# A change to a kernel

A Trainium2 kernel in raw Bass. Each change is traced through the code before it is run; then its result is given, and at the end why.

## The inputs

From the reference program:

~~~python
D_MODEL = 2048
BATCH = 1
SEQ = 256
DEPTH = 2
CHUNK = 64
N_META = 16
N_MIXERS = 2
N_MLA = (DEPTH + N_MIXERS - 1) // N_MIXERS
N_LRU = DEPTH // N_MIXERS
MLA_HEADS = 16
Q_LORA = 512
KV_LORA = 512
QK_NOPE = 128
QK_ROPE = 64
V_HEAD = 128
ROPE_THETA = 10000.0
Q_BLOCK = 128
D_RNN = D_MODEL
RNN_BLOCKS = 16
RNN_BW = D_RNN // RNN_BLOCKS
CONV_W = 4
LRU_C = 8.0
D_FF = -(-8 * D_MODEL // (3 * 256)) * 256
RMS_EPS = 1e-6
NEG_BIG = -1e30
HEAD_DIM = 64
HALF_DIM = HEAD_DIM // 2
N_MIXERS_2 = 4
N_HEADS_PER_MIXER = 8
MIX_WIDTH = N_MIXERS_2 * N_HEADS_PER_MIXER * HEAD_DIM
IN_COLS = 4 * MIX_WIDTH + N_HEADS_PER_MIXER
N_QK_NORMED = 3
DILATED_SEGMENTS = ((128, 1), (512, 4), (2048, 16))
MOBA_BLOCK = 256
MOBA_TOPK = 3
MOBA_Q_CHUNK = 64
NEG = -1e30
SCALE = HEAD_DIM ** -0.5
_drawn_inputs = setup_inputs
def setup_inputs(seed=0):
    out = dict(first_inputs(seed))
    for name, value in second_inputs(seed + 1).items():
        if name != "x":
            out[name + "_2"] = value
    return out
def setup_inputs(seed=0):
    import zlib
    import numpy as np
    out = dict(_drawn_inputs(seed))
    spreads = {}
    factors = {'norm_mix': 4.079,
     'mla_q_norm': 8.0,
     'mla_kv_norm': 8.0,
     'lru_b_gate_a': 8.0,
     'lru_b_gate_x': 8.0,
     'norm_gain_2': 4.891,
     'q_norm_gain_2': 8.0,
     'k_norm_gain_2': 8.0}
    for name, (base, spread) in spreads.items():
        noise = np.random.default_rng([zlib.crc32(name.encode()), seed]).standard_normal(out[name].shape)
        drawn = base * np.exp(spread * noise) if base else spread * noise
        out[name] = __import__('jax').numpy.asarray(drawn.astype(out[name].dtype))
    for name, factor in factors.items():
        out[name] = (out[name] * factor).astype(out[name].dtype)
    return out
~~~

## The kernel

This version passes the check below. Parts that the changes do not touch are left out, as marked.

~~~python
from contextlib import ExitStack
import concourse.bass as bass
import numpy as np
from concourse import mybir
F32 = mybir.dt.float32
F32R = mybir.dt.float32r
ALU = mybir.AluOpType
ACT = mybir.ActivationFunctionType
X = mybir.AxisListType.X
P = 128
D = 2048
KD = D // P
# ... lines 13 to 33 left out
MIX = 2048
SCALE2 = HD ** -0.5
RAW = 4
SLOT = 11 * 256
PASS_SLOTS = 4
PAIRS = HEADS // 2
UQ = 2 * QK
QT = ((0, 0, 80), (80, 128, 208), (144, 384, 272))
MS = 656
def vector_columns():
    sizes = [("norm_mix", 2 * KD), ("norm_ffn", 2 * KD), ("norm_final", KD), ("q_norm", NC_LORA),
             ("kv_norm", NC_LORA), ("conv_w", CONV * KD), ("conv_b", KD), ("b_ga", KD), ("b_gx", KD),
             ("lam", KD), ("norm_2", 2 * KD), ("qg2", 6), ("kg2", 6), ("fb2", 16)]
    at, n = {}, 0
    for name, size in sizes:
        at[name] = n
        n += size
    return at, n
def table_columns():
    sizes = [("ident", P), ("ones", P), ("pairs", P), ("swap", P), ("cos", T), ("sin", T),
             ("mla_mask", MS), ("dil_mask", 384), ("causal", 384), ("stick", 384),
             ("after", P), ("upto8", P), ("ones8", P)]
    at, n = {}, 0
    for name, size in sizes:
        at[name] = (n, n + size)
        n += size
    return at, n
def constant_tables():
    at, n = table_columns()
    out = np.zeros((P, n), np.float32)
    p = np.arange(P)
    def put(name, value):
        out[:, at[name][0]:at[name][1]] = value
    put("ident", np.eye(P))
    put("ones", 1.0)
    put("pairs", p[:, None] // HD == p[None, :] // HD)
    put("swap", p[:, None] == (p[None, :] // HD) * HD + (p[None, :] % HD + HD // 2) % HD)
    inv = np.float32(1.0) / (np.float32(10000.0) ** (np.arange(0, HD, 2, dtype=np.float32) / np.float32(HD)))
    ang = np.arange(T, dtype=np.float32)[:, None] * inv[None, :].astype(np.float32)
    row = p % HD % (HD // 2)
    sign = np.where(p % HD < HD // 2, -1.0, 1.0)
    put("cos", np.cos(ang).T[row])
    put("sin", np.sin(ang).T[row] * sign[:, None])
    chunk = np.where(np.arange(T) < META, 0, 1 + (np.arange(T) - META) // CHUNK)
    masks = np.zeros((P, MS), np.float32)
    for q0, at_key, keys in QT:
        masks[:, at_key:at_key + keys] = np.where(chunk[None, :keys] <= chunk[np.minimum(q0 + p, T - 1)][:, None], 0.0, NEG)
    put("mla_mask", masks)
    def two_tiles(f):
        return np.concatenate([f(p[:, None], p[None, :]), f(P + p[:, None], np.arange(2 * P)[None, :])], 1)
    def dilated(q, k):
        d = q - k
        count = ((d >= 0) & (d <= 128)) * 1 + ((d >= 0) & (d % 4 == 0)) + ((d >= 0) & (d % 16 == 0))
        return np.where(count > 0, np.log(np.maximum(count, 1)), NEG)
    put("dil_mask", two_tiles(dilated))
    put("causal", two_tiles(lambda q, k: np.where(k <= q, 0.0, NEG)))
    k = p[:, None]
    put("stick", np.concatenate([k < np.arange(2 * P)[None, :], k < p[None, :]], 1))
    put("after", p[:, None] > p[None, :])
# ... lines 93 to 99 stand in the diff
    with ExitStack() as ctx:
        sems = {}
        def sem(name):
            sems[name] = ctx.enter_context(nc.semaphore(name))
            return sems[name]
        def sb(name, shape, dt=F32, stack=ctx):
            return stack.enter_context(nc.sbuf_tensor(name, shape, dt))
        h = sb("h", [P, KD, T])
        x_hi = sb("x_hi", [P, KD, T], F32R)
        x_lo = sb("x_lo", [P, KD, T], F32R)
        raw = sb("raw", [P, RAW, SLOT])
        w_hi = sb("w_hi", [P, 2, SLOT], F32R)
        w_lo = sb("w_lo", [P, 2, SLOT], F32R)
        tab = sb("tab", [P, NT])
        vec = sb("vec", [P, NV])
        sq = sb("sq", [P, 2, 2, T])
        acc = sb("acc", [P, 2, T])
        rstd = sb("rstd", [P, T])
        ones = sb("ones", [P, P])
        xn = sb("xn", [P, 4, T])
        with ExitStack() as s:
            c_hi = sb("c_hi", [P, 2 * NC_LORA, T], F32R, s)
            c_lo = sb("c_lo", [P, 2 * NC_LORA, T], F32R, s)
            cr = sb("cr", [P, 2 * NC_LORA, T], F32, s)
            kr_raw = sb("kr_raw", [P, T], F32, s)
            kr = sb("kr", [P, T], F32, s)
            rmix = sb("rmix", [P, T], F32, s)
            eps_r = sb("eps_r", [P, T], F32, s)
            mean_eps = sb("mean_eps", [P, T], F32, s)
            qn = sb("qn", [P, 2, T], F32, s)
            qr_raw = sb("qr_raw", [P, T], F32, s)
            qr = sb("qr", [P, T], F32, s)
            kn = sb("kn", [P, 2, T], F32, s)
            vT = sb("vT", [P, 2, T], F32, s)
            vv = sb("vv", [P, 4, 3, VH], F32, s)
            r1 = sb("r1", [P, T], F32, s)
            r2 = sb("r2", [P, T], F32, s)
            ms = sb("ms", [P, 2, MS], F32, s)
            mpt = sb("mpt", [P, 2, 528], F32, s)
            mstat = sb("mstat", [P, 3, 2, 3], F32, s)
        with ExitStack() as s:
            hid_hi = sb("hid_hi", [P, KH, T], F32R, s)
            hid_lo = sb("hid_lo", [P, KH, T], F32R, s)
            sil = sb("sil", [P, 2, T], F32, s)
            gated = sb("gated", [P, 2, T], F32, s)
        with ExitStack() as s:
            yb = sb("yb", [P, KD, SEQ], F32, s)
            xb = sb("xb", [P, 4, T + CONV - 1], F32, s)
            xc = sb("xc", [P, 4, T], F32, s)
            xc_hi = sb("xc_hi", [P, 4, T], F32R, s)
            xc_lo = sb("xc_lo", [P, 4, T], F32R, s)
            lr = sb("lr", [P, 4, T], F32, s)
            li = sb("li", [P, 4, T], F32, s)
            la = sb("la", [P, 4, T], F32, s)
            lb = sb("lb", [P, 4, T], F32, s)
            lt = sb("lt", [P, 4, T], F32, s)
            lvec = sb("lvec", [P, 6, KD], F32, s)
        with ExitStack() as s:
            yT = sb("yT", [P, KD, SEQ], F32, s)
            qk = sb("qk", [P, 4, SEQ], F32, s)
            t1 = sb("t1", [P, 4, SEQ], F32, s)
            t2 = sb("t2", [P, 4, SEQ], F32, s)
            head_hl = sb("head_hl", [P, 2, 4, SEQ], F32R, s)
            pairs_r = sb("pairs_r", [P, P], F32R, s)
            v2 = sb("v2", [P, 2, SEQ], F32, s)
            s2 = sb("s2", [P, 4, 384], F32, s)
            p2 = sb("p2", [P, 4, 384], F32, s)
            g2 = sb("g2", [P, 2, SEQ], F32, s)
            st2 = sb("st2", [P, 3, 8], F32, s)
            lf = sb("lf", [P, 3, 16], F32, s)
            lf_wide = sb("lf_wide", [P, 2, P], F32, s)
            cum_hi = sb("cum_hi", [P, SEQ], F32R, s)
            cum_lo = sb("cum_lo", [P, SEQ], F32R, s)
            sel_r = sb("sel_r", [P, 8], F32R, s)
            acc_gained = xn[:, 0:2, 0:SEQ]
            r_final = xn[:, 0, 0:SEQ]
            eps_r2 = xn[:, 2, 0:SEQ]
            r_tok = sb("r_tok", [P, 2, 8], F32, s)
            cq = xn[:, 2, SEQ:SEQ + 16].rearrange("p (a b) -> p a b", a=2)
        ps = ctx.enter_context(nc.psum_tensor("ps", [P, 8, 512], F32))
        def tb(name, rows=slice(0, P)):
            a, b = TC[name]
            return tab[rows, a:b]
        def vc(name, i=0, n=1):
            if isinstance(i, int):
                return vec[:, VC[name] + i:VC[name] + i + n]
            return vec[:, bass.ds(VC[name] + i, n)]
        landed = [sem(f"landed{i}") for i in range(RAW)]
        first_in = sem("first_in")
        hi_half = sem("hi_half")
        lo_half = sem("lo_half")
        slot_half = sem("slot_half")
        rmix_made = sem("rmix_made")
        eps_added = sem("eps_added")
        eps_r_made = sem("eps_r_made")
        hi_made = sem("hi_made")
        lo_made = sem("lo_made")
        slot_done = sem("slot_done")
        pair_free = [sem("pair0_free"), sem("pair1_free")]
        tables_in = sem("tables_in")
# ... lines 200 to 205 stand in the diff
        acc_folded = sem("acc_folded")
        ln_made = sem("ln_made")
        rstd_made = sem("rstd_made")
        xn_made = sem("xn_made")
        xhi_made = sem("xhi_made")
        x_ready = sem("x_ready")
        sp_hi = sem("sp_hi")
        sp_ready = sem("sp_ready")
        ahead_hi = sem("ahead_hi")
        ahead_ready = sem("ahead_ready")
        pads_made = sem("pads_made")
        kr_rot = sem("kr_rot")
        kr_part = sem("kr_part")
        kr_made = sem("kr_made")
        q_done = sem("q_done")
        qn_out = sem("qn_out")
        qr_out = sem("qr_out")
        q_swapped = sem("q_swapped")
        r1_made = sem("r1_made")
        qr_made = sem("qr_made")
        r2_made = sem("r2_made")
        k_done = sem("k_done")
        v_done = sem("v_done")
        kn_out = sem("kn_out")
        vt_out = sem("vt_out")
        v_turned = sem("v_turned")
        vv_out = sem("vv_out")
        ms_made = sem("ms_made")
        ms_masked = sem("ms_masked")
        ms_max = sem("ms_max")
        ms_exp = sem("ms_exp")
        ms_rec = sem("ms_rec")
        mp_made = sem("mp_made")
        mpt_made = sem("mpt_made")
        mpt_out = sem("mpt_out")
        mo_made = sem("mo_made")
        mo_hi = sem("mo_hi")
        mo_ready = sem("mo_ready")
        sil_made = sem("sil_made")
        gated_made = sem("gated_made")
        hidhi_made = sem("hidhi_made")
        hid_ready = sem("hid_ready")
        lam_abs = sem("lam_abs")
        lam_exp = sem("lam_exp")
        r_chain = sem("r_chain")
        lvec_chain = sem("lvec_chain")
        pad_made = sem("pad_made")
        gelu_made = sem("gelu_made")
        conv_step = sem("conv_step")
        xch_made = sem("xch_made")
        xc_ready = sem("xc_ready")
        g_done = sem("g_done")
        sig_made = sem("sig_made")
        abt_made = sem("abt_made")
# ... lines 260 to 312 left out
        def after(place, turns, slots=4, blocks=1):
# ... lines 314 to 317 left out
        FT = FH // 256
        FFN = [after(WO, 4), None]
# ... lines 320 to 323 left out
        B2 = after(FFN[1], 2 * (FT + 4))
        UNITS = 8
        LT = 2 * UNITS + 4
# ... lines 327 to 337 left out
        N_Q = N_MIX0.next(KD, scaled=False)
        N_KV = N_Q.next(NC_LORA)
        N_FFN0 = N_KV.next(NC_LORA)
        N_MIX1 = N_FFN0.next(KD, scaled=False)
        N_FFN1 = N_MIX1.next(KD, scaled=False)
        N_FIN = N_FFN1.next(KD, scaled=False)
        N_GAINED = N_FIN.next(KD, scaled=False)
        N_NEXT = N_GAINED.next(KD, False, False)
# ... lines 346 to 357 left out
        def cols(w, k0, kn, col, n=256):
            v = w.rearrange("(k p) n -> p k n", p=P)[:, k0:k0 + kn, :]
            return v[:, :, col:col + n] if isinstance(col, int) else v[:, :, bass.ds(col, n)]
        def slot_view(t, i, kn, n):
            return t[:, i, 0:kn * n].rearrange("p (k n) -> p k n", k=kn)
        def pieces(n, width, half):
            if n in VF_SLOTS:
# ... lines 365 to 367 left out
            r, hi, lo = raw[:, n % RAW, w], w_hi[:, n % 2, w], w_lo[:, n % 2, w]
            if n == HEAD.n - 1:
                k = KD // 2
                r = raw[:, n % RAW, half * k * ROPE:(half + 1) * k * ROPE].rearrange("p (k c) -> p k c", k=k)
# ... lines 372 to 387 left out
        VF = 256 + 8
        WVF = 8 * VF
        VF_SLOTS = (B2.n + 4, B2.n + 6)
        def first_part(width):
            return {W8: 4 * 256, W11: 4 * 256, WG: 4 * 256, WVF: 4 * VF, 4 * UQ: 2 * UQ}[width]
        block = ctx.enter_context(nc.Block())
        @block.sync
        def _(sp):
            def load(n, rn, src, kn, width, first=False):
                if not first:
                    sp.wait_ge(lo_made, n - RAW + 1 + 4 * rn)
                sp.dma_start(slot_view(raw, n % RAW, kn, width), src).then_inc(landed[n % RAW], 16)
            def latents(t):
                for i in range(4):
                    load(4 * t + i, 0, cols(mla_w_in, 8 * (i // 2), 8, 512 * t + 256 * (i % 2)), 8, 256)
            xv = xT.rearrange("(k p) t -> p k t", p=P)
            def tokens_in(i):
                sp.dma_start(h[:, 4 * i:4 * i + 4, :], xv[:, 4 * i:4 * i + 4, :]).then_inc(x_in[i], 16)
            tokens_in(0)
            sp.dma_start(vec[:], vecs).then_inc(vecs_in, 16)
            sp.dma_start(slot_view(raw, 0, 8, 256)[:, 0:4, :], cols(mla_w_in, 0, 4, 0)).then_inc(first_in, 16)
            sp.dma_start(slot_view(raw, 0, 8, 256)[:, 4:8, :], cols(mla_w_in, 4, 4, 0)).then_inc(landed[0], 16)
            tokens_in(1)
            load(1, 0, cols(mla_w_in, 0, 8, 256), 8, 256, True)
            tokens_in(2)
            load(2, 0, cols(mla_w_in, 8, 8, 0), 8, 256, True)
            tokens_in(3)
            load(3, 0, cols(mla_w_in, 8, 8, 256), 8, 256, True)
            sp.dma_start(tab[:], tables).then_inc(tables_in, 16)
            latents(1)
            load(8, 0, cols(mla_w_in, 0, KD, Q_LORA + KV_LORA, ROPE), KD, ROPE)
            def pair_slots(i, r):
                load(HEAD.n + 2 * i, r, cols(mla_w_uq, 0, 4, (2 * r + i) * UQ, UQ), 4, UQ)
                load(HEAD.n + 2 * i + 1, r, cols(mla_w_ukv, 0, 4, (2 * r + i) * 512, 512), 4, 512)
            def exchange(hs):
                sp.wait_ge(qr_out, hs + 1)
                if hs == 0:
                    sp.wait_ge(kr_made, 1)
                else:
                    sp.wait_ge(qr_made, hs)
                for a in range(4):
                    sp.dma_start(r2[32 * a:32 * a + 32, :],
                                 qr_raw[32 * (a ^ 1):32 * (a ^ 1) + 32, :]).then_inc(q_swapped, 16)
            def square_slots(place, w, r, i):
                load(place.n + i, r, cols(w, 8 * (i // 2), 8, 512 * r + 256 * (i % 2)), 8, 256)
            def square(place, w, begin=0):
                with sp.Fori(begin, 4) as r:
                    for i in range(4):
                        square_slots(place, w, r, i)
            pair_slots(0, 0)
            pair_slots(1, 0)
            pair_slots(0, 1)
            exchange(0)
            pair_slots(1, 1)
            exchange(1)
            for r in range(2, PAIRS // 2):
                for i in range(2):
                    pair_slots(i, r)
                    exchange(2 * (r - 1) + i)
            def ffn(f):
                for half in range(2):
                    with sp.Fori(0, FT) as r:
                        for i in range(4):
                            load(up_place(f, half).n + i, r,
                                 cols(ffn_w_gu[f], 8 * (i // 2), 8, FF * (i % 2) + FH * half + 256 * r), 8, 256)
                    with sp.Fori(0, 4) as r:
                        for i in range(4):
                            load(down_place(f, half).n + i, r,
                                 cols(ffn_w_down[f], KH * half + 11 * (i // 2), 11, 512 * r + 256 * (i % 2)), 11, 256)
            for i in range(4):
                square_slots(WO, mla_w_o, 0, i)
                if i % 2 == 1:
                    exchange(PAIRS - 2 + i // 2)
            square(WO, mla_w_o, 1)
            ffn(0)
            with sp.Fori(0, 4) as r:
                for part in range(2):
                    for i in range(4 - 2 * part):
                        load(LRU.n + 4 * part + i, LRT * r,
                             cols(lru_w_in, 8 * (i // 2), 8, D * part + 512 * r + 256 * (i % 2)), 8, 256)
                for x in range(2):
                    load(LRU.n + 6 + x, LRT * r,
                         lru_y_gates[:, bass.ds(2 * r + x, 1), :], 1, WG)
            for half in range(2):
                for i in range(4):
                    load(LWO.n + 4 * half + i, 0, cols(lru_w_o, 8 * half, 8, 256 * i), 8, 256)
# ... lines 474 to 488 stand in the diff
                sp.wait_ge(y2_made, before(u, ROTATED) + 1 + PER_LAYER[ROTATED] * layer)
                for a in range(4):
                    sp.dma_start(t2[32 * a:32 * a + 32, :, :],
                                 qk[32 * (a ^ 1):32 * (a ^ 1) + 32, :, :]).then_inc(halves_swapped, 16)
            for layer in range(2):
                unit_slots(layer, 0, 0)
                unit_slots(layer, 0, 1)
                for u in range(1, UNITS):
                    for part in range(2):
                        unit_slots(layer, u, part)
                with sp.Fori(0, 4) as r:
                    for i in range(4):
                        k0 = KD * layer + 8 * (i // 2)
                        load(B2.n + 8 * UNITS + i, r + LT * layer,
                             wo2[:, k0:k0 + 8, bass.ds(512 * r + 256 * (i % 2), 256)], 8, 256)
            end = after(B2, 2 * LT)
            out_k = outT.rearrange("(k p) t -> p k t", p=P)
            for r in range(4):
                for x in range(2):
                    sp.wait_ge(pair_free[x], end.p[x] - 3 + r)
                    two = slice(4 * r + 2 * x, 4 * r + 2 * x + 2)
                    sp.dma_start(out_k[:, two, :], h[:, two, META:T]).then_inc(out_done, 16)
            sp.wait_ge(out_done, 8 * 16)
        @block.tensor
        def _(pe):
            def use_slot(n, rn, kn, width, k0, a_hi, a_lo, outs, first, last, moving_weights=False, at_chunk=None,
                         more=None, ahead=None):
                hi, lo = slot_view(w_hi, n % 2, kn, width), slot_view(w_lo, n % 2, kn, width)
                half = 4 if kn == 11 else kn // 2
                for k in range(kn):
                    if k == 0:
                        pe.wait_ge(lo_half, n + 1 + 4 * rn)
                    if k == half:
                        mm.then_inc(slot_half, 1)
                        pe.wait_ge(lo_made, n + 1 + 4 * rn)
                    if at_chunk is not None:
                        at_chunk(k0 + k)
                    x_of = (a_hi[:, k0 + k, :], a_lo[:, k0 + k, :])
                    if ahead is not None and k0 + k < 4:
                        x_of = (ahead[:, 0, k, :], ahead[:, 1, k, :])
                    for out, c in outs:
                        for i, (w, x) in enumerate(((hi, x_of[0]), (hi, x_of[1]), (lo, x_of[0]))):
                            l, r = (x[:, c], w[:, k, :]) if moving_weights else (w[:, k, c], x)
                            mm = pe.matmul(out, l, r, start=first and k == 0 and i == 0,
                                           stop=last and k == kn - 1 and i == 2)
                if more:
                    mm = more()
                mm.then_inc(slot_done, 1)
            def bank(b, n=T, rows=slice(0, P)):
                return ps[rows, b, 0:n]
            def pair_wait(x, count):
                if not isinstance(count, int) or count > 0:
                    pe.wait_ge(pair_free[x], count)
# ... lines 542 to 574 left out
            def latent_squares(k):
                if k == KD // 2:
                    sum_squares(N_KV, 2, T, 5)
            use_slot(8, 0, KD, P, 0, xh, xl, [(bank(7), slice(0, P))], True, True, at_chunk=latent_squares)
# ... lines 579 to 586 left out
            def project(hs, r, begins=False):
                n = HEAD.n + 2 * hs
                w = slot_view(w_hi, n % 2, 4, UQ), slot_view(w_lo, n % 2, 4, UQ)
# ... lines 590 to 595 left out
                pe.wait_ge(lo_made, n + 1 + 4 * r)
# ... lines 597 to 605 left out
                w = slot_view(w_hi, n % 2, 4, 512), slot_view(w_lo, n % 2, 4, 512)
# ... lines 607 to 614 left out
                pe.wait_ge(lo_made, n + 1 + 4 * r)
# ... lines 616 to 697 left out
            def last_pair(k):
                if k == KD - 5:
                    values(PAIRS - 1, 0, (5, 7))
                if k == KD - 2:
                    pe.wait_ge(mo_ready, HEADS)
                if k == KD - 1:
# ... lines 704 to 760 left out
            for layer in range(2):
# ... lines 762 to 815 left out
                def both_parts(table, first_bank):
                    for x in range(2):
                        for part in range(2):
                            mm = pe.matmul(ps[:, first_bank + x, :], table[:],
                                           head_hl[:, part, 2 * x:2 * x + 2, :].rearrange("p a t -> p (a t)"),
                                           start=part == 0, stop=part == 1)
# ... lines 822 to 829 left out
                rl = LT * layer
# ... lines 831 to 833 left out
                for u in range(UNITS):
                    place = after(B2, 2 * u)
# ... lines 836 to 849 left out
                        pe.matmul(ps[:, 7, 24:32], tb("upto8"), lf[:, 2, 8:16], start=False, stop=True)
                        pe.matmul(ps[:, 7, 256:384], lf_wide[:, 0, :], tb("upto8"), start=True, stop=True)
                        pe.matmul(ps[:, 7, 384:512], lf_wide[:, 0, :], tb("ones8"), start=True, stop=False)
                        pe.matmul(ps[:, 7, 384:512], lf_wide[:, 1, :], tb("upto8"), start=False,
                                  stop=True).then_inc(cq_summed, 1)
                    def behind_first(u=u):
                        if u > 0:
                            values2(u - 1)
                        else:
                            turn_factors()
                        head_squares(u)
                    behind = {0: behind_first}
                    if u == 1:
                        behind[1] = sum_forget
                    turn(after(place, 1), rl, rl, 8, xh2, xl2, SEQ, behind=behind, values=True,
                         value_cols=VF if u == 0 else 256)
                    scores2(u)
                out_place = after(B2, 2 * UNITS)
                def result_split(k):
                    if k % 2 == 0:
                        if k < 4:
                            pe.wait_ge(ahead_ready, 2 * layer + k // 2 + 1)
                        else:
                            pe.wait_ge(sp_ready, 8 + 6 * layer + k // 2 - 1)
                def late_half(x, chunks):
                    n = out_place.n + 2 + x
                    hi, lo = slot_view(w_hi, n % 2, 8, 256), slot_view(w_lo, n % 2, 8, 256)
                    for k in chunks:
                        if k in (8, 12):
                            pe.wait_ge((lo_half, lo_made)[k // 12], n + 1 + 4 * rl)
                        if x == 1 and k == 11:
                            values2(UNITS - 1)
                        if x == 0:
                            result_split(k)
                        for m in range(2):
                            for i, (w, a) in enumerate(((hi, xh2), (hi, xl2), (lo, xh2))):
                                mm = pe.matmul(bank(2 * x + m, SEQ), w[:, k - 8, P * m:P * m + P], a[:, k, :], start=False,
                                               stop=k == KD - 1 and i == 2)
                        if k == 11:
                            mm.then_inc(slot_half, 1)
                    return mm
                for x in range(2):
                    pair_wait(x, out_place.p[x] + rl)
                    use_slot(out_place.n + x, rl, 8, 256, 0, xh2, xl2,
                             [(bank(2 * x + m, SEQ), slice(P * m, P * m + P)) for m in range(2)], True, False,
                             at_chunk=result_split if x == 0 else None, ahead=head_hl)
                late_half(0, range(8, 14))
                turn_probs2(UNITS - 1)
                late_half(1, range(8, 14))
                late_half(0, (14, 15)).then_inc(slot_done, 1)
                late_half(1, (14, 15)).then_inc(slot_done, 1)
                with pe.Fori(1, 4) as r:
                    turn(out_place, r + rl, r + rl, 8, xh2, xl2, SEQ, ahead=head_hl)
        @block.scalar
# ... lines 904 to 909 stand in the diff
                    e = act.activation(h_part, r, ACT.Copy)
                e.then_inc(hi_half, 1)
                if between:
                    between()
                if n >= 2:
                    act.wait_ge(slot_done, n - 1 + 4 * rn)
                for r, h_part, _ in pieces(n, width, 1):
                    e = act.activation(h_part, r, ACT.Copy)
                e.then_inc(hi_made, 1)
            def square(nm, src, b, tokens, sym=0):
                if b >= 2:
                    act.wait_ge(acc_made, nm.a0 + b + 9 * sym)
                act.activation(sq[:, b % 2, :, 0:tokens], src, ACT.Square).then_inc(sq_made, 1)
            def rsqrt(nm, width, tokens, b=4, sym=0):
                act.wait_ge(ss_made, nm.n0 + 1 + sym)
                act.activation(rstd[:, 0:tokens], ps[:, b, 0:tokens], ACT.Ln, bias=EPS, scale=1.0 / width).then_inc(ln_made, 1)
                act.wait_ge(ln_made, nm.n0 + 1 + sym)
                act.activation(rstd[:, 0:tokens], rstd[:, 0:tokens], ACT.Exp, scale=-0.5).then_inc(rstd_made, 1)
            def upper(nm, chunks, to, tokens, sym=0, behind=None):
                for c in range(chunks):
                    act.wait_ge(xn_made, nm.x0 + c + 1 + 16 * sym)
                    act.activation(to[:, c, 0:tokens], xn[:, c % 4, 0:tokens], ACT.Copy).then_inc(xhi_made, 1)
                    if behind:
                        behind(c)
            def split_ahead(src, to):
                for b in range(2):
                    act.activation(to[:, 0, 2 * b:2 * b + 2, :], src[:, 2 * b:2 * b + 2, :], ACT.Copy).then_inc(ahead_hi, 1)
            def split(src, blocks, tokens):
                for b in blocks:
                    act.activation(x_hi[:, 2 * b:2 * b + 2, 0:tokens], src[:, 2 * b:2 * b + 2, :], ACT.Copy).then_inc(sp_hi, 1)
            def start(place, width, rn=0):
                for i in range(2):
                    hi(place.n + i, rn, width)
            def turn(place, rn, width, read_out, tail, before_last=None, behind_first=None, rounded=False):
                if not rounded:
                    hi(place.n + 2, rn, width)
                    if before_last:
                        before_last()
                    hi(place.n + 3, rn, width)
                if tail:
                    hi(place.n + 4, rn, tail)
                read_out(0)
                if behind_first:
                    behind_first()
                if tail:
                    hi(place.n + 5, rn, tail)
                read_out(1)
            def nothing(x):
                pass
            def turns(place, count, width, read_out=lambda r: nothing, tail=None, add=0, begin=0):
                with act.Fori(begin, count - 1) as r:
                    turn(place, r + add, width, read_out(r), width)
                turn(place, count - 1 + add, width, read_out(count - 1), tail)
            def squares_of(place, nm, tokens, add=0, sym=0):
# ... lines 964 to 979 left out
            act.activation(w_hi[:, 0, 0:W8 // 2], raw[:, 0, 0:W8 // 2], ACT.Copy).then_inc(hi_half, 1)
            act.wait_ge(landed[0], 16)
            act.activation(w_hi[:, 0, W8 // 2:W8], raw[:, 0, W8 // 2:W8], ACT.Copy).then_inc(hi_made, 1)
# ... lines 983 to 1001 left out
            for t, nm in enumerate((N_Q, N_KV)):
                def latents(x):
                    act.wait_ge(slot_done, 4 * t + x + 3)
                    src = ps[:, 2 * x:2 * x + 2, 0:T]
                    act.activation(cr[:, 4 * t + 2 * x:4 * t + 2 * x + 2, :], src, ACT.Copy)
                    act.wait_ge(acc_made, nm.a0)
                    act.activation(sq[:, x, :, :], src, ACT.Square).then_inc(sq_made, 1)
# ... lines 1009 to 1019 left out
                else:
# ... lines 1021 to 1024 left out
                    hi(8, 0, KD * P)
# ... lines 1026 to 1101 left out
            def ffn_gain(f):
                return lambda c: vc("norm_ffn", KD * f + c)
            def layer_gain(layer):
                return lambda c: vc("norm_2", KD * layer + c)
# ... lines 1106 to 1139 left out
            ffn(0, N_FFN0, T, N_MIX1, lambda c: vc("norm_mix", KD + c))
# ... lines 1141 to 1232 left out
            hi(B2.n + 2, 0, W8)
            gained_squares(range(4))
            hi(B2.n + 3, 0, W8)
            gained_squares(range(4, 8))
            for layer in range(2):
                rl = LT * layer
# ... lines 1239 to 1271 left out
                for u in range(UNITS):
                    n = B2.n + 8 * u
                    is_normed = unit_kind(u)[1]
                    nd = before(u, NORMED) + PER_LAYER[NORMED] * layer
                    def queries_keys(x):
                        act.wait_ge(slot_done, n + x + 3 + 4 * rl)
                        src = ps[:, 2 * x:2 * x + 2, 0:SEQ]
                        act.activation(qk[:, 2 * x:2 * x + 2, :], src, ACT.Copy)
                        act.activation(t1[:, 2 * x:2 * x + 2, :], src, ACT.Square).then_inc(pair_free[x], 1)
                        if x == 1:
                            act.wait_ge(pair_free[1], B2.p[1] + 2 * u + 1 + rl)
                            act.activation(head_hl[:, 0, :, :], t1[:], ACT.Copy).then_inc(sq2_hi, 1)
                    turn(after(B2, 2 * u), rl, W8, queries_keys if is_normed else nothing, W8,
# ... lines 1285 to 1299 left out
                    def values_gates(x):
                        act.wait_ge(slot_done, n + 4 + x + 3 + 4 * rl)
                        if x == 0:
                            if u == 0:
                                act.wait_ge(r_tok_made, 1 + layer)
                                act.activation(lf[:, 0, :].rearrange("p (a b) -> p a b", a=2), ps[:, 0:2, 256:VF],
# ... lines 1306 to 1312 left out
                        else:
                            act.wait_ge(pair_free[1], B2.p[1] + 2 * u + 2 + rl)
# ... lines 1315 to 1319 left out
                    turn(after(B2, 2 * u + 1), rl, W8, values_gates, W8, before_last=behind_norm)
                out_place = after(B2, 2 * UNITS)
# ... lines 1322 to 1328 left out
                out_place = after(out_place, LT * layer)
# ... lines 1330 to 1343 left out
        def _(dve):
            def lo(n, rn, width, between=None):
# ... lines 1346 to 1354 left out
                e.then_inc(lo_made, 1)
# ... lines 1356 to 1367 left out
            def norm(nm, src, chunks, gain, hi_to, lo_to, tokens, sym=0, behind=None):
# ... lines 1369 to 1373 left out
                for c in range(chunks):
                    dst = xn[:, c % 4, 0:tokens] if lo_to is not None else src[:, c, :]
                    dve.scalar_tensor_tensor(dst, src[:, c, :], gain(c), rstd[:, 0:tokens],
# ... lines 1377 to 1383 left out
            def split_ahead(src, to, count):
                for b in range(2):
                    dve.wait_ge(ahead_hi, count + b + 1)
                    dve.tensor_tensor(to[:, 1, 2 * b:2 * b + 2, :], src[:, 2 * b:2 * b + 2, :],
                                      to[:, 0, 2 * b:2 * b + 2, :].bitcast(F32), ALU.subtract).then_inc(ahead_ready, 1)
            def split(src, blocks, tokens, count):
                for b in blocks:
                    dve.wait_ge(sp_hi, count + b + 1)
                    dve.tensor_tensor(x_lo[:, 2 * b:2 * b + 2, 0:tokens], src[:, 2 * b:2 * b + 2, :],
# ... lines 1393 to 1455 left out
            dve.tensor_tensor(vc("norm_2", 0, KD), vc("norm_2", 0, KD), vc("norm_final", 0, KD), ALU.mult).then_inc(gains_made, 1)
# ... lines 1457 to 1464 left out
            dve.tensor_tensor(w_lo[:, 0, 0:W8 // 2], raw[:, 0, 0:W8 // 2], w_hi[:, 0, 0:W8 // 2].bitcast(F32),
                              ALU.subtract).then_inc(lo_half, 1)
            dve.wait_ge(hi_made, 1)
            dve.tensor_tensor(w_lo[:, 0, W8 // 2:W8], raw[:, 0, W8 // 2:W8], w_hi[:, 0, W8 // 2:W8].bitcast(F32),
                              ALU.subtract).then_inc(lo_made, 1)
# ... lines 1470 to 1497 left out
            lo(8, 0, KD * P)
# ... lines 1499 to 1586 left out
            def ffn_gain(f):
                return lambda c: vc("norm_ffn", KD * f + c)
# ... lines 1589 to 1620 left out
            ffn(0, N_FFN0, T, N_MIX1, lambda c: vc("norm_mix", KD + c))
            lam = vc("lam", 0, KD)
            dve.scalar_tensor_tensor(lvec[:, 0, :], lam, -1.0, lam, ALU.mult, ALU.max).then_inc(lam_abs, 1)
            dve.memset(xb[:, :, 0:CONV - 1], 0.0).then_inc(pad_made, 1)
            def factors():
# ... lines 1626 to 1631 left out
                e, s, s_s, sp = (lvec[:, i, :] for i in (1, 2, 4, 5))
# ... lines 1633 to 1637 left out
                link(dve.memset(sp, 1.0 / (2 * terms + 1)))
                for i in range(terms - 1, -1, -1):
                    link(dve.tensor_tensor(sp, sp, s_s, ALU.mult))
                    link(dve.tensor_scalar(sp, sp, 1.0 / (2 * i + 1), None, ALU.add))
                link(dve.scalar_tensor_tensor(sp, sp, 2.0, s, ALU.mult, ALU.mult))
                link(dve.tensor_scalar(s, lam, -1.0, 0.0, ALU.mult, ALU.max))
                link(dve.tensor_tensor(sp, sp, s, ALU.add))
                link(dve.tensor_scalar(lvec[:, 1, :], sp, -LRU_C, None, ALU.mult))
                link(dve.tensor_scalar(lvec[:, 2, :], sp, -2.0 * LRU_C, None, ALU.mult))
                dve.tensor_scalar(lvec[:, 3, :], sp, LRU_C, None, ALU.mult).then_inc(lvec_chain, 1)
# ... lines 1648 to 1673 left out
            def lru_turn(r, first, before_tail=None):
# ... lines 1675 to 1681 left out
                def conv(x):
                    dve.wait_ge(pair_free[x], LRU.p[x] + 1 + rn)
                    for w in range(CONV):
                        for c in range(2):
                            chunk = 2 * x + c
                            src, dst = xb[:, chunk, w:w + T], xc[:, chunk, :]
                            wv = vc("conv_w", KD * w + chunk + 4 * r)
                            if w == 0:
                                i = dve.tensor_scalar(dst, src, wv, vc("conv_b", chunk + 4 * r), ALU.mult, ALU.add)
                            else:
                                dve.wait_ge(conv_step, 8 * x + 2 * w + c - 1 + 16 * r)
                                i = dve.scalar_tensor_tensor(dst, src, wv, dst, ALU.mult, ALU.add)
# ... lines 1694 to 1765 left out
            def layer_gain(layer):
                return lambda c: vc("norm_2", KD * layer + c)
# ... lines 1768 to 1774 left out
            lo(B2.n + 2, 0, W8)
            gained_sums(range(4))
            lo(B2.n + 3, 0, W8)
# ... lines 1778 to 1786 left out
            for layer in range(2):
                rl = LT * layer
# ... lines 1789 to 1865 left out
                for u in range(UNITS):
                    m, is_normed, rotated = unit_kind(u)
                    n = B2.n + 8 * u
# ... lines 1869 to 1939 left out
                        split(yT, (2, 3), SEQ, 6 + 6 * layer)
                    if u == 0:
                        dve.wait_ge(rstd_made, R_MADE[layer])
                    dve.tensor_tensor(g2[:], ps[:, 2:4, 0:SEQ], rms(SEQ), ALU.mult).then_inc(pair_free[1], 1)
                    if u == 0:
                        dve.wait_ge(f_out, 1 + layer)
                        for tt in range(2):
                            f = dve.scalar_tensor_tensor(lf[:, 0, 8 * tt:8 * tt + 8], lf[:, 0, 8 * tt:8 * tt + 8],
                                                         r_tok[:, tt, 0:1], vc("fb2", 8 * layer, 8), ALU.mult, ALU.add)
                        f.then_inc(f_chain, 1)
                    if u < UNITS - 1:
                        lo(n + 9, rl, W8)
                    if u == 0:
                        dve.wait_ge(f_chain, 1 + 3 * layer)
                        dve.scalar_tensor_tensor(lf[:, 1, :], lf[:, 0, :], -1.0, lf[:, 0, :],
                                                 ALU.mult, ALU.max).then_inc(f_chain, 1)
                        dve.tensor_scalar(lf[:, 2, :], lf[:, 0, :], -1.0, 0.0, ALU.mult, ALU.max).then_inc(f_chain, 1)
                    if layer == 0 and u in (1, 2, 3, 4):
                        final_h(range(4 * u - 4, 4 * u))
                out_place = after(B2, 2 * UNITS)
                masked_scores(UNITS - 1, lambda: lo(out_place.n + 1, rl, W8))
                split(yT, (4, 5, 6), SEQ, 6 + 6 * layer)
                lo(out_place.n + 2, rl, W8)
                probabilities(UNITS - 1)
                lo(out_place.n + 3, rl, W8)
                turned(UNITS - 1)
                gated_result(UNITS - 1)
                split(yT, (7,), SEQ, 6 + 6 * layer)
                out_place = after(out_place, LT * layer)
                if layer == 0:
                    clear(N_NEXT)
                    dve.wait_ge(h_final, KD)
                wout = add_residual(out_place, SEQ, None if layer else N_NEXT)
                lo(out_place.n + 4, 0, W8, lambda: wout(0)(0))
                lo(out_place.n + 5, 0, W8)
                wout(0)(1)
                if layer == 0:
                    into_norm(out_place, W8, N_NEXT, layer_gain(1), SEQ, 1)
                else:
                    turns(out_place, 4, W8, wout, begin=1)
def kernel(**inputs):
    import concourse.bacc as bacc
    from concourse.bass_utils import run_bass_kernel_spmd
    a = {k: np.asarray(v) for k, v in inputs.items()}
    def feature(v):
        v = v.reshape(-1, P)
        return v.T
    heads = lambda g: np.tile(g.reshape(6, HD), (1, 2)).T
    vecs = np.concatenate([
        feature(a["norm_mix"]), feature(a["norm_ffn"]), feature(a["norm_final"]), feature(a["mla_q_norm"]),
        feature(a["mla_kv_norm"]), feature(a["lru_conv_w"]), feature(a["lru_conv_b"]), feature(a["lru_b_gate_a"]),
        feature(a["lru_b_gate_x"]), feature(a["lru_lambda"]), feature(a["norm_gain_2"]),
        heads(a["q_norm_gain_2"]), heads(a["k_norm_gain_2"]),
# ... lines 1993 to 2004 stand in the diff
        "lru_w_o": a["lru_w_o"][0], "ffn_w_gu": a["ffn_w_gu"], "ffn_w_down": a["ffn_w_down"],
        "w_in_2": w_in_2, "w_out_2": a["w_out_2"],
    }
    arrays = {k: np.ascontiguousarray(v) for k, v in arrays.items()}
    nc = bacc.Bacc("TRN2", target_bir_lowering=False, num_devices=1, dynamic_dma_scratch_size=1024)
    aps = {k: nc.dram_tensor(k + "_dram", v.shape, F32, kind="ExternalInput").ap() for k, v in arrays.items()}
    outT = nc.dram_tensor("outT_dram", (D, SEQ), F32, kind="ExternalOutput").ap()
    build(nc, outT=outT, **aps)
    r = run_bass_kernel_spmd(nc, [{k + "_dram": v for k, v in arrays.items()}], core_ids=[0])
    return np.ascontiguousarray(r.results[0]["outT_dram"].T).reshape(1, SEQ, D)
~~~

## The check

Each version is built for the chip and then run in the instruction-level simulator with its race detector on. The run must end, and the outputs must be finite and agree with the reference within bounds. A version can fail by a data race, a semaphore race, a deadlock, NaN or inf, wrong values, a read of memory that it has not written, or a refusal by the build. The simulator fills memory that was never written with NaN and refuses most reads of bytes that still belong to an earlier tile.

## Change 1, to the kernel above

~~~diff
--- before.py
+++ after.py
@@ -93,7 +93,7 @@
     put("upto8", 8.0 * (p[:, None] <= p[None, :]))
     put("ones8", 8.0)
     return out
-def build(nc, xT, vecs, tables, w_vf, mla_w_in, mla_w_uq, mla_w_ukv, mla_w_o, lru_w_in, lru_y_gates,
+def build(nc, xT, vecs, tables, wf, mla_w_in, mla_w_uq, mla_w_ukv, mla_w_o, lru_w_in, lru_y_gates,
           lru_w_o, ffn_w_gu, ffn_w_down, w_in_2, w_out_2, outT):
     VC, NV = vector_columns()
     TC, NT = table_columns()
@@ -200,6 +200,7 @@
         ones_made = sem("ones_made")
         vecs_in = sem("vecs_in")
         x_in = [sem(f"x_in{i}") for i in range(4)]
+        wf_in = sem("wf_in")
         sq_made = sem("sq_made")
         acc_made = sem("acc_made")
         ss_made = sem("ss_made")
@@ -474,15 +475,19 @@
             square(LWO, lru_w_o, 2)
             ffn(1)
             w2 = w_in_2.rearrange("l d n -> (l d) n").rearrange("(k p) n -> p k n", p=P)
-            wvf2 = w_vf.rearrange("l d n -> (l d) n").rearrange("(k p) n -> p k n", p=P)
+            wf2 = wf.rearrange("p (k c) -> p k c", c=8)
             wo2 = w_out_2.rearrange("l d n -> (l d) n").rearrange("(k p) n -> p k n", p=P)
             def unit_slots(layer, u, part):
                 for i in range(4):
                     c0, k0 = MIX * (2 * part + i % 2) + 256 * u, KD * layer + 8 * (i // 2)
-                    if u == 0 and part == 1 and i % 2 == 0:
-                        load(B2.n + 4 + i, LT * layer, wvf2[:, k0:k0 + 8, :], 8, VF)
+                    n, src = B2.n + 4 * part + i, w2[:, k0:k0 + 8, c0:c0 + 256]
+                    if n in VF_SLOTS:
+                        sp.wait_ge(lo_made, n - RAW + 1 + 4 * LT * layer)
+                        wide = slot_view(raw, n % RAW, 8, VF)
+                        sp.dma_start(wide[:, :, 256:VF], wf2[:, k0:k0 + 8, :]).then_inc(wf_in, 16)
+                        sp.dma_start(wide[:, :, 0:256], src).then_inc(landed[n % RAW], 16)
                     else:
-                        load(B2.n + 4 * part + i, 2 * u + LT * layer, w2[:, k0:k0 + 8, c0:c0 + 256], 8, 256)
+                        load(n, 2 * u + LT * layer, src, 8, 256)
                     if u > 0 and part == 0 and i == 2 and unit_kind(u - 1)[2]:
                         swap_halves(layer, u - 1)
             def swap_halves(layer, u):
@@ -904,6 +909,8 @@
         def _(act):
             def hi(n, rn, width, wider=False, between=None):
                 act.wait_ge(landed[n % RAW], 16 * (n // RAW + 1) + 16 * rn)
+                if n in VF_SLOTS:
+                    act.wait_ge(wf_in, 16 * (VF_SLOTS.index(n) + 1 + 2 * (rn // LT)))
                 if n >= 2:
                     act.wait_ge(slot_done if wider or n == VF_SLOTS[0] else slot_half, n - 1 + 4 * rn)
                 for r, h_part, _ in pieces(n, width, 0):
@@ -1993,12 +2000,12 @@
         np.broadcast_to(a["forget_bias_2"].reshape(1, 16), (P, 16))], axis=1)
     assert vecs.shape[1] == vector_columns()[1]
     w_in_2 = a["w_in_2"]
-    w_vf = np.concatenate([w_in_2[:, :, 2 * MIX:2 * MIX + 256], w_in_2[:, :, 4 * MIX:]], axis=2)
+    wf = w_in_2[:, :, 4 * MIX:].reshape(2 * KD, P, 8).transpose(1, 0, 2).reshape(P, -1)
     y = a["lru_w_in"][0][D // 2:, D:].reshape(KD // 2, P, 8, 256).transpose(1, 2, 0, 3).reshape(P, 8, -1)
     gates = np.stack([a["lru_w_gate_a"][0], a["lru_w_gate_x"][0]], axis=1).transpose(2, 0, 1, 3).reshape(P, 8, -1)
     arrays = {
         "xT": np.concatenate([a["meta_tokens"], a["x"][0]], axis=0).T,
-        "vecs": vecs, "tables": constant_tables(), "w_vf": w_vf,
+        "vecs": vecs, "tables": constant_tables(), "wf": wf,
         "mla_w_in": a["mla_w_in"][0], "mla_w_uq": a["mla_w_uq"][0], "mla_w_ukv": a["mla_w_ukv"][0],
         "mla_w_o": a["mla_w_o"][0], "lru_w_in": a["lru_w_in"][0],
         "lru_y_gates": np.concatenate([y, gates], axis=2),
~~~

### Trace

1. Hunks in order.
- `build` takes `wf` in place of `w_vf`.
- A new semaphore `wf_in` appears.
- `unit_slots`: the view `wf2` is [128, 32, 8]. The test `u == 0 and part == 1 and i % 2 == 0` becomes `n in VF_SLOTS`. The taken branch has its own `lo_made` wait and two DMAs into `raw[:, n % 4]`, on `wf_in` and `landed[n % RAW]`.
- `hi` on the scalar engine gains a wait on `wf_in`.
- The host builds `wf` instead of `w_vf`.

2. Host layout. `w_in_2[:, :, 4*MIX:]` is [2, 2048, 8]. The reshape gives [32, 128, 8], the transpose [128, 32, 8], and the last reshape [128, 256]. Row p, chunk k holds feature k*128+p, with layer 1 starting at k = 16. `wf2[:, k0:k0 + 8, :]` with `k0 = KD * layer + 8 * (i // 2)` takes k0 = 0 and 8 for layer 0, 16 and 24 for layer 1. The names agree between `arrays`, `aps` and `build`. This closes.

3. Operand shapes and bytes. `wide` is [128, 8, 264], 2112 of the 2816 columns of `SLOT`. One DMA writes columns 256 to 263 and the other 0 to 255 of each chunk, so the two are disjoint and fill 264 together. Sources are [128, 8, 8] and [128, 8, 256], F32 to F32, from DRAM to SBUF on the sync queue. No cast or PSUM is involved. `w2` at part 1, i = 0 or 2 has c0 = 2*2048 + 256u, which at u = 0 is the column the old concatenation took. Legal.

4. Unit 0, layer 0, `wf_in`. For n = B2.n+4 the queue waits `lo_made` >= B2.n+1 and issues the first forget DMA, +16. For n = B2.n+6 it waits `lo_made` >= B2.n+3 and issues the second, +16 on the same semaphore. The scalar engine waits `wf_in` >= 16 for the first and >= 32 for the second, since `VF_SLOTS.index(n) + 1` is 1 then 2. Question: must the first have landed, or been consumed, before the second is issued?

5. The condition for issuing the second is that slot B2.n+2 has been split by the vector engine. The printed prologue does that before the layer loop: `lo(B2.n + 2, 0, W8)` and then `lo(B2.n + 3, 0, W8)`. Neither depends on slot B2.n+4. The load for B2.n+5 between them waits `lo_made` >= B2.n+2 only. So both forget DMAs can be in flight while the scalar engine still stands before `wf_in` >= 16.

6. Does anything else order the first DMA before the read? The preceding `landed[n % RAW]` wait covers the 256 wide columns of the same slot, issued later on the same queue. The Trainium skill, on DMA, says completion is not FIFO per issuing engine. It also says that two DMAs in flight sharing one semaphore can fill the count of the earlier one, and it asks for one semaphore per in-flight slot. The strongly ordered increments give some order within each SDMA engine, but not a general one over the k engines of different transfers. Taken alone, the wait for 16 can therefore be met by increments of both DMAs, and the reads of columns 256 to 263 follow it. The existing code gives each in-flight transfer that is awaited alone its own semaphore: `x_in[i]`, `first_in` against `landed[0]`, and `landed` per slot. The four swap DMAs on `q_swapped` also share one, but their waiting lines are left out. The suspicion stands: a semaphore race on `wf_in`.

7. The 32 wait in layer 0 needs both DMAs of unit 0, if no third has been issued. For that, the branch condition has to be read for u = 1.

8. In `unit_slots`, `n = B2.n + 4 * part + i` carries no u; the unit went into `rn = 2 * u + LT * layer`. For u = 1, part = 1, i = 0, n is again B2.n+4, which is in `VF_SLOTS = (B2.n + 4, B2.n + 6)`. The old line limited this to u = 0; the new one takes the forget branch in all eight units.

9. Consequence at u = 1. The branch waits `lo_made` >= n - 4 + 1 + 0 = B2.n+1, where the old `load` waited B2.n+1+8 = B2.n+9. Just before, part 0, i = 3 waited B2.n+3-3+8 = B2.n+8, meaning slots through B2.n+7 are split. Slot B2.n+8 was loaded into `raw[:, B2.n % 4]` and need not be split. The DMA for slot B2.n+12 goes to the same ring place, since (B2.n+4) % 4 = B2.n % 4, while B2.n+8 is in flight or being read. That is a data race, with `landed` also incremented by two unordered transfers.

10. The reader at u = 1 uses index B2.n+12, which is not in `VF_SLOTS`. It takes the plain 256 stride, while the data lies with stride 264, so the values would also be wrong from unit 1 on. A middle unit, u = 4, has the same: the wait lacks 8*4 = 32 counts. For u = 7 it lacks 56. `wf_in` takes 16 increments of 16 in a layer instead of two, so the layer 1 waits of 48 and 64 are met by units of layer 0.

11. Hang check: each `landed` still gets 16 per load, so no count falls short, and `wf_in` only runs high. The new waits on `lo_made` are lower than before. No deadlock arises from these lines.

12. Order of the findings. The unit 0 wait on `wf_in` comes first. To reach the unit 1 overwrite, the sync queue must pass `lo_made` >= B2.n+8, which requires slot B2.n+4 to have been rounded and thus its `wf_in` wait already passed. On every schedule the ambiguous wait precedes the data race of step 9, which is itself certain. The forecast is a semaphore race on `wf_in` in unit 0 of layer 0. The `raw` overwrite at unit 1 is the second fault and the nearest alternative, should the detector accept the shared count. Wrong values come after that.

Verdict before the run: it fails with a semaphore race (chance of passing: 2 in 100).

### Result

The version failed with a data race.

~~~text
RaceCondition: Single-core race (core 0)
WRITE(raw) without proper synchronization with prior op READ(raw) which is Activation instruction #1235, but this WRITE is only synchronized with Activation instructions through #1234. The current op is SDMA packets on HWDGE queue of SP (qSPDynamicHW) engines 0,1,2,3,4,5,6,7,8,9,10,11,12,13,14,15 (#386 on engine 0).
Prior Instruction I-18180 : ACT Activation wait:S[slot_half]>=336 out=[dt.float32r@w_hi_set+2816:[[5632, 128], [1, 1024]]] in=[dt.float32@raw_set+2816:[[11264, 128], [1, 1024]], 0, 1, 0] func=ActivationFunctionType.Copy  update:S[hi_half]++1
Current Instruction I-708 :  SP DMACopy wait:S[lo_made]>=330 out=[dt.float32@raw_set+3072:[[11264, 128], [264, 8], [1, 8]]] in=[dt.float32@wf_dram_set:[[256, 128], [8, 8], [1, 8]]] queue=qSPDynamicHW mode=Copy oob_is_err=True cce_op=AluOpType.bypass single_packet=False ant_dge_precooked=True  update:S[wf_in]+=16
~~~

## Trying a fix

Steps 8 and 9: with `B2.n` = 329, `lo_made` >= 330 in I-708 is unit 1's reload of n = 333, slot index 341. It overwrites index 337 (336 + 1), which I-18180 reads from `raw` place 1. Step 6's shared `wf_in` count is separated too.

~~~diff
--- before.py
+++ after.py
@@ -201,5 +201,5 @@
         vecs_in = sem("vecs_in")
         x_in = [sem(f"x_in{i}") for i in range(4)]
-        wf_in = sem("wf_in")
+        wf_in = [sem(f"wf_in{i}") for i in range(2)]
         sq_made = sem("sq_made")
         acc_made = sem("acc_made")
@@ -482,8 +482,8 @@
                     c0, k0 = MIX * (2 * part + i % 2) + 256 * u, KD * layer + 8 * (i // 2)
                     n, src = B2.n + 4 * part + i, w2[:, k0:k0 + 8, c0:c0 + 256]
-                    if n in VF_SLOTS:
+                    if u == 0 and n in VF_SLOTS:
                         sp.wait_ge(lo_made, n - RAW + 1 + 4 * LT * layer)
                         wide = slot_view(raw, n % RAW, 8, VF)
-                        sp.dma_start(wide[:, :, 256:VF], wf2[:, k0:k0 + 8, :]).then_inc(wf_in, 16)
+                        sp.dma_start(wide[:, :, 256:VF], wf2[:, k0:k0 + 8, :]).then_inc(wf_in[VF_SLOTS.index(n)], 16)
                         sp.dma_start(wide[:, :, 0:256], src).then_inc(landed[n % RAW], 16)
                     else:
@@ -911,5 +911,5 @@
                 act.wait_ge(landed[n % RAW], 16 * (n // RAW + 1) + 16 * rn)
                 if n in VF_SLOTS:
-                    act.wait_ge(wf_in, 16 * (VF_SLOTS.index(n) + 1 + 2 * (rn // LT)))
+                    act.wait_ge(wf_in[VF_SLOTS.index(n)], 16 * (1 + rn // LT))
                 if n >= 2:
                     act.wait_ge(slot_done if wider or n == VF_SLOTS[0] else slot_half, n - 1 + 4 * rn)
~~~

Units 1 to 7 return to `load` with `2 * u` in the wait and the plain stride. Each forget slot has its own count, 16 in layer 0 and 32 in layer 1, and layer 1's increment follows layer 0's read through `lo_made`. One more semaphore is used; no space is added. The remaining risk is a left-out line that handles `VF_SLOTS` differently, which seems small since unit 0 ran without a report. Chance of passing: 93 in 100.

The patched version passed the check.

The run confirms that the patched lines together pass the check; the patched version was not run on a chip. The test `u == 0` cures the overwrite, and no overlap or part of the change is given up. No run tested the split of `wf_in` alone, so its need is not proven. `B2.n` = 329 is stated as fact but rests on left-out lines; it is likely. The printed lines show no other place to mend.

## Why change 1 failed

A ring place may be rewritten only after its previous slot is split; the rule comes from `load` and the message. Before the change, `u == 0` kept the special branch to one unit and `2 * u + LT * layer` carried the unit into the wait. A chip would be harmed: no printed wait holds the write back until index 337 is split, and units 1 to 7 would also be read at stride 256 from data laid at 264 (not run).

The trace in hindsight. Steps 8 and 9 found the real cause with the right counts. Steps 6 and 12 went wrong by ranking the `wf_in` wait above it. Step 6 said the order was "not a general one over the k engines of different transfers" without working out k. Both DMAs into a slot have 128 partitions as the slowest dim on each side, so by the Trainium skill's DMA page k is 16 for each. The semaphore write lands after every earlier write of that SDMA engine. The full `landed[n % RAW]` wait, on the later DMA of the same slot, therefore already covers the forget columns, whatever meets `wf_in` >= 16.

The shared count is weak as a signal for one slot. Nothing orders the increments of the two forget DMAs across the SDMA engines, so step 6 is right that both can meet a wait for 16 taken alone; here the full `landed[n % RAW]` wait in front of it already shows that the first forget DMA's increments have landed. The run reports only the data race; unit 0's waits for 16 and 32 on `wf_in` had passed before it without a report. The patched version avoids the shared count with a semaphore per slot, `wf_in[VF_SLOTS.index(n)]`. No run isolates that part.

Step 11's "lower than before" holds for units 1 to 7 only; unit 0's waits are unchanged.

To carry over. When a load's special branch is chosen by a slot number that leaves out the unit, list every unit that takes it and compare its ring wait with the plain load's. Before ranking a shared DMA count first, work out k and see whether a later full wait already covers the data.
